# A change to a kernel

A Trainium2 kernel in Tile. Each change is traced through the code before it is run; then its result is given, and at the end why.

## The inputs

From the reference program:

~~~python
D_MODEL = 1024
BATCH = 1
SEQ = 1024
DEPTH = 2
N_CONV_LAYERS = DEPTH // 2
N_ATTN_LAYERS = DEPTH - N_CONV_LAYERS
N_HEADS = 8
HEAD_DIM = D_MODEL // (2 * N_HEADS)
V_HEAD_DIM = 2 * HEAD_DIM
CONV_WIDTH = 31
FFN_CONV_WIDTH = 3
D_FF = ((8 * D_MODEL // 3 + 255) // 256) * 256
N_BUCKETS = 32
MAX_DISTANCE = 128
MAX_EXACT = N_BUCKETS // 2
Q_BLOCK = 128
EPS = 1e-6
kernel_name = "yoco_conformer_diffattn_hybrid"
_drawn_inputs = setup_inputs
def setup_inputs(seed: int = 0) -> dict:
    key = jax.random.key(seed)
    ks = jax.random.split(key, 25)
    f32 = jnp.float32
    def nrm(k, shape, s):
        return jax.random.normal(k, shape, f32) * s
    D, F, H, A, Bn = D_MODEL, D_FF, N_HEADS, N_CONV_LAYERS, N_ATTN_LAYERS
    return {
        "x": nrm(ks[0], (BATCH, SEQ, D), 1.0),
        "c": nrm(ks[1], (BATCH, D), 1.0),
        "mod_w": nrm(ks[2], (DEPTH, D, 6 * D), D ** -0.5),
        "mod_b": nrm(ks[3], (DEPTH, 6 * D), 0.02),
        "norm_g": 1.0 + nrm(ks[4], (DEPTH, 4, D), 0.05),
        "cm_w1": nrm(ks[5], (A, D, 2 * D), D ** -0.5),
        "cm_b1": nrm(ks[6], (A, 2 * D), 0.02),
        "cm_dw": nrm(ks[7], (A, CONV_WIDTH, D), CONV_WIDTH ** -0.5),
        "cm_dwb": nrm(ks[8], (A, D), 0.02),
        "cm_ln_g": 1.0 + nrm(ks[9], (A, D), 0.05),
        "cm_ln_b": nrm(ks[10], (A, D), 0.02),
        "cm_w2": nrm(ks[11], (A, D, D), D ** -0.5),
        "cm_b2": nrm(ks[12], (A, D), 0.02),
        "kv_norm_g": 1.0 + nrm(ks[13], (D,), 0.05),
        "w_k": nrm(ks[14], (D, H * 2 * HEAD_DIM), D ** -0.5),
        "w_v": nrm(ks[15], (D, H * V_HEAD_DIM), D ** -0.5),
        "w_q": nrm(ks[16], (Bn, D, H * 2 * HEAD_DIM), D ** -0.5),
        "lam": nrm(ks[17], (Bn, 4, HEAD_DIM), 0.1),
        "subln_g": 1.0 + nrm(ks[18], (Bn, V_HEAD_DIM), 0.05),
        "w_o": nrm(ks[19], (Bn, H * V_HEAD_DIM, D), (H * V_HEAD_DIM) ** -0.5),
        "rel_bias": nrm(ks[20], (N_BUCKETS, H), 0.5),
        "ffn_w_in": nrm(ks[21], (DEPTH, D, 2 * F), D ** -0.5),
        "ffn_dw": nrm(ks[22], (DEPTH, FFN_CONV_WIDTH, 2 * F), FFN_CONV_WIDTH ** -0.5),
        "ffn_dwb": nrm(ks[23], (DEPTH, 2 * F), 0.02),
        "ffn_w_out": nrm(ks[24], (DEPTH, F, D), F ** -0.5),
    }
def setup_inputs(seed=0):
    import zlib
    import numpy as np
    out = dict(_drawn_inputs(seed))
    spreads = {}
    factors = {'cm_b1': 4.677, 'cm_ln_b': 3.483, 'lam': 3.822, 'ffn_dwb': 3.51}
    for name, (base, spread) in spreads.items():
        noise = np.random.default_rng([zlib.crc32(name.encode()), seed]).standard_normal(out[name].shape)
        drawn = base * np.exp(spread * noise) if base else spread * noise
        out[name] = __import__('jax').numpy.asarray(drawn.astype(out[name].dtype))
    for name, factor in factors.items():
        out[name] = (out[name] * factor).astype(out[name].dtype)
    return out
~~~

## The kernel

This version passes the check below. Parts that the changes do not touch are left out, as marked.

~~~python
import itertools
import math
from contextlib import ExitStack
import numpy as np
import concourse.bass as bass
import concourse.tile as tile
from concourse import mybir
from concourse.masks import make_identity
from concourse._compat import with_exitstack
F32 = mybir.dt.float32
F32R = mybir.dt.float32r
I32 = mybir.dt.int32
# ... lines 13 to 15 left out
P = 128
S = 1024
# ... lines 18 to 21 left out
NH = 8
HD = 64
F = 2816
FC = F // P
# ... lines 26 to 33 left out
NHT = 8
NDG = 2
NXT = 2
NTAP = 3
NSG = 1
TA, TB = 7, 0
P1, P2, P3, P4 = 1, 1, 0.7, 1
BPOS = [6]
BMID = 4
GPOS = 2
XB = 0
SQA, SQB = 0, 8
NCB, CBE = 44, 60
MB = 10
AE, BE = 52, 52
FBN, WOP = 54, 6
ZB0 = 2
GW = 384
PARTS = [(0, 8), (8, 16), (16, 22)]
PARTS_LAST = [(0, 6), (6, 12), (12, 18), (18, 22)]
COLS = {}
NCOL0 = 2 * 6 * 8 + 2 * 4 * 8
_n = 0
for _name, _w in [("modb", 2 * 6 * 8), ("normg", 2 * 4 * 8), ("kvg", 8), ("b1", 16), ("dw", CW * 8),
                  ("dwb", 8), ("lng", 8), ("lnb", 8), ("fdw", 2 * 3 * 44), ("fdwb", 2 * 44), ("subg", 1)]:
# ... lines 59 to 69 stand in the diff
BSRC = {1: (0, 0), 2: (0, 1), 3: (1, 1)}
TSRC = {5: (0, 0), 4: (0, 1), 7: (1, 0), 6: (1, 1)}
ASRC = {1: 0, 7: 1, 2: 2, 4: 3, 5: 4, 6: 5, 3: 6}
def interleave(main, *others):
    state = [[g, n, a, b, 0] for g, n, a, b in others]
    step = 0
    for _ in main:
        step += 1
        for st in state:
            g, n, a, b, done = st
            want = n if step >= b else int(n * max(0, step - a) / (b - a))
            while st[4] < want:
                if next(g, "end") == "end":
                    st[4] = 10 ** 9
                else:
                    st[4] += 1
    for st in state:
        for _ in st[0]:
            pass
def drain(g):
    for _ in g:
        pass
@with_exitstack
def trunk(ctx: ExitStack, tc: tile.TileContext, x, mw, cols, grow, w1, w2, wk, wv, wq, wo, win, wout, relb, onehot, lamr, out):
    nc = tc.nc
    V, A, G, T = nc.vector, nc.scalar, nc.gpsimd, nc.tensor
    dma = nc.sync.dma_start
    PSUM = bass.MemoryType.PSUM
    cst = ctx.enter_context(tc.tile_pool(name="cst", bufs=1))
    dr = ctx.enter_context(tc.tile_pool(name="dr", bufs=1, space=bass.MemoryType.DRAM))
    hT = ctx.enter_context(tc.tile_pool(name="hT", bufs=NHT))
    front = ExitStack()
    fc = front.enter_context(tc.tile_pool(name="fc", bufs=1))
    wp = front.enter_context(tc.tile_pool(name="wp", bufs=NW))
    big = front.enter_context(tc.tile_pool(name="big", bufs=1))
    pu = front.enter_context(tc.tile_pool(name="pu", bufs=2, space=PSUM))
    py = front.enter_context(tc.tile_pool(name="py", bufs=4, space=PSUM))
    pm = front.enter_context(tc.tile_pool(name="pm", bufs=2, space=PSUM))
    uid = [0]
    def nm(s):
        uid[0] += 1
        return f"{s}_{uid[0]}"
# ... lines 112 to 118 left out
        return pool.tile([P, 512], F32, tag=tag, name=nm(name or "P" + tag))
# ... lines 120 to 122 left out
    G.memset(ones, 1.0)
    crow = fc.tile([P, D], F32, name="crow")
    dma(out=crow, in_=grow[1].broadcast_to([P, D]))
    sv0 = cst.tile([P, NCOL0], F32, name="sv0")
    dma(out=sv0, in_=cols[:, 0:NCOL0])
# ... lines 128 to 149 left out
    def wsplit(src, mk=None):
        raw = wp.tile([P, 1024], F32, tag="raw", bufs=NRAW, name=nm("raw"))
        dma(out=raw, in_=src)
        plan["debt"] += plan["pool"]
        e = V
        if plan["debt"] >= 1.0:
            plan["debt"] -= 1.0
            e = G
        if mk is not None:
# ... lines 159 to 172 left out
    def hpair():
        return hT.tile([P, 512], F32R, tag="h", name=nm("hT")), hT.tile([P, 512], F32R, tag="l", name=nm("hT"))
# ... lines 175 to 185 left out
    def tokmm(act, wsrc, nh, evac, rows_in_turn=False, post=None):
# ... lines 187 to 196 left out
        if rows_in_turn:
            ws = [wsplit(wsrc(nh, pr)) for pr in range(n // 2)]
            for t in range(NT):
# ... lines 200 to 202 left out
                if post is not None:
# ... lines 204 to 206 left out
        for pr in range(n // 2):
            w = wsplit(wsrc(nh, pr))
            for f in (2 * pr, 2 * pr + 1):
# ... lines 210 to 214 left out
        if post is not None:
# ... lines 216 to 222 left out
    ALL = slice(0, D)
    def halfcols(nh):
        return slice(nh * 512, (nh + 1) * 512)
# ... lines 226 to 231 left out
    def transposing(xn, res, *outs, keep=None):
        for k in range(KC):
            ps = pbank(pm, "m")
            for t in range(NT):
                T.transpose(ps[:, t * P:(t + 1) * P], xn[t][:, k * P:(k + 1) * P], ident)
            for r, (mk, scale, shift) in zip(res, outs):
                hf = s2('hf')
                if shift is None:
                    A.activation(hf, ps, AF.Copy, scale=scale[:, k:k + 1])
                else:
                    A.activation(hf, ps, AF.Identity, bias=shift[:, k:k + 1], scale=scale[:, k:k + 1])
                if keep is not None:
                    dma(out=keep[k // 2][:, (k % 2) * 512:(k % 2 + 1) * 512], in_=hf)
                hi, lo = mk()
                V.tensor_copy(hi, hf)
                V.tensor_tensor(out=lo, in0=hf, in1=hi.bitcast(F32), op=ALU.subtract)
                r.append((hi, lo))
            yield
    def transposed(xn, mk, scale, shift):
        res = []
        drain(transposing(xn, [res], (mk, scale, shift)))
# ... lines 253 to 264 left out
    def load_late(y, src):
        xt = s4()
        G.tensor_copy(xt[0:1, 0:1], y[0:1, 0:1])
        dma(out=xt, in_=src)
# ... lines 269 to 288 left out
        dma(out=raw, in_=mw[l, v, k])
# ... lines 290 to 301 left out
    def mod_scale(l, v, g, r):
        yield from mod_col(l, v, r)
        mod_gain(l, g, r)
    def gate_row(l, v, g, r, gdr=None):
        m = sm(8)
        yield from mod_col(l, v, m)
        V.tensor_tensor(out=m, in0=m, in1=col("normg", (l * 4 + g) * 8, 8), op=ALU.mult)
        if gdr is None:
            gdr = dr.tile([1, D], F32, name=nm("gdr"))
        dma(out=gdr[0].rearrange("(k p) -> p k", p=P), in_=m)
        if r is not None:
            dma(out=r, in_=gdr.broadcast_to([P, D]))
# ... lines 314 to 317 left out
    def chain(*gs):
        for g in gs:
            yield from g
    xd = [[dr.tile([P, D], F32, name=f"xd{i}_{t}") for t in range(2 * NT)] for i in range(3)]
    def ffn(l, half, hT, y, gn, ss2, parts=PARTS, last=None):
        def wsrc(part):
            return lambda nh, pr: wout[l, nh, (part[0] // 2) + pr]
        for ip, part in enumerate(parts):
            gts = []
            for i in range(*part):
                ts = []
                for ch in (i, i + FC):
                    ps = pbank(pu, "u")
                    featmm(ps, [wsplit(win[l, ch])], hT)
# ... lines 332 to 352 left out
            for nh in range(2):
                def evac(t, nh, ps):
                    sl = slice(nh * 512, (nh + 1) * 512)
# ... lines 356 to 359 left out
                def post(t, nh):
                    gated(y, t, nh, gn, ss2, G if last and nh == 1 else None)
# ... lines 362 to 364 left out
                yield from tokmm(gts, wsrc(part), nh, evac, last is not None and nh == 1 and end, post if end else None)
    def alongside(f, g):
# ... lines 367 to 372 left out
        drain(g)
    ENDSETS = [[0, 1], [2, 3]]
    def glu(cv, half, c, psa, psg):
# ... lines 376 to 378 left out
        if half == 0:
            G.memset(u[:, 0:HIST], 0.0)
# ... lines 381 to 386 left out
    def conv(cv, c, u, res, csum, ntap, pool, tag):
# ... lines 388 to 402 left out
        if c == 1:
            G.tensor_tensor(out=csum, in0=res[0], in1=acc, op=ALU.add)
        elif c > 1:
            G.tensor_tensor(out=csum, in0=csum, in1=acc, op=ALU.add)
        yield
    def lnorm_stats(cs_, csum, npool, out):
# ... lines 409 to 411 left out
        for k in range(KC):
            V.scalar_tensor_tensor(out=cs_[k], in0=psm, scalar=-1.0 / D, in1=cs_[k], op0=ALU.mult, op1=ALU.add)
            if k < npool:
                sq = csum if k == 0 else s2()
                A.activation(sq, cs_[k], AF.Square)
                if k > 0:
                    G.tensor_tensor(out=csum, in0=csum, in1=sq, op=ALU.add)
# ... lines 419 to 431 left out
    def lnorm_silu(cs_, y, mk, res, pool=()):
        for k in range(KC):
            (G if k in pool else V).tensor_tensor(out=cs_[k], in0=cs_[k], in1=y, op=ALU.mult)
# ... lines 435 to 441 left out
    s_m0, sh_m0, s_f0, sh_f0, s_m1, sh_m1, s_f1, sh_f1 = [c8(f"mod{n}") for n in range(8)]
# ... lines 443 to 457 left out
    cv_open = ExitStack()
    cv = cv_open.enter_context(tc.tile_pool(name="cv", bufs=1))
# ... lines 460 to 472 left out
    trA = transposing(load_x(0), [hTs[0]], (hpair, s_m0, sh_m0))
# ... lines 474 to 497 left out
    for c in range(KC):
# ... lines 499 to 503 left out
        if mm is not None:
            nxt.append(glu(cv, 0, c + 2, *mm))
        drain(g)
        if c == XB:
            drain(transposing(load_x(1), [hTs[1]], (gpair, s_m0, sh_m0)))
# ... lines 509 to 512 left out
    dma(out=b2, in_=grow[0].broadcast_to([P, D]))
    def w2_half(half, zs, between=(), also=iter(())):
# ... lines 515 to 520 left out
        for nh in range(2):
            for _ in tokmm(zs, lambda nh, pr: w2[nh, pr], nh, evac, post=post):
# ... lines 523 to 525 left out
            if nh == 0:
                drain(between)
        return residual(y, ss2, half, lambda t: x[t], lambda t: xd[0][t])
    rA = []
    drain(lnorm_stats(cA, sumA, SQA, rA))
    zA = []
    drain(lnorm_silu(cA, rA[0], hpair, zA, (2, 5, 7)))
    w1_b(BMID)
    drain(gate_row(0, 2, 1, gn_m0))
    xn = w2_half(0, zA, chain(mod_scale(0, 4, 2, s_f0), mod_col(0, 3, sh_f0)))
    w1_b(8)
    hA = transposed(xn, hpair, s_f0, sh_f0)
    cB, rB = [], []
    sumB = cv.tile([P, 512], F32, tag='csum', name='sumB')
    def conv_b():
        for c in range(KC):
            yield from conv(cv, c, us[c], cB, sumB, TB, pm, "m")
        yield from lnorm_stats(cB, sumB, SQB, rB)
    yA, ssA = ytiles("yf"), sm(8)
    f = ffn(0, 0, hA, yA, gn_f0, ssA)
    interleave(itertools.islice(f, 60), (conv_b(), NCB, 0, CBE),
               (chain(gate_row(0, 5, 3, gn_f0), mod_scale(1, 1, 0, s_m1), mod_col(1, 0, sh_m1)), 24, MB, 60))
    zB = []
    alongside(f, lnorm_silu(cB, rB[0], gpair, zB))
    xnA = residual(yA, ssA, 0, lambda t: xd[0][t], lambda t: xd[1][t])
    qd = [[dr.tile([P, 2, 512], F32, name=f"qd{h}_{half}") for half in range(2)] for h in range(NH)]
    kd = [dr.tile([P, 2, S], F32, name=f"kd{h}") for h in range(NH)]
    vd = [dr.tile([NT, P, 2, D], F32, name=f"vd{half}") for half in range(2)]
    od = [[dr.tile([P, 512], F32, name=f"od{h}_{half}") for half in range(2)] for h in range(NH)]
    rbt = cst.tile([P, NH], F32, name="rbt")
    G.memset(rbt, 0.0)
    G.memset(rbt[32:64, :], NEG)
    dma(out=rbt[0:32, :], in_=relb)
    zcol = cst.tile([P, 1], F32, name="zcol")
    G.memset(zcol, 0.0)
    gd = []
    def strips():
        oh = s4()
        dma(out=oh[:, 0:GW], in_=onehot)
        for h in range(NH):
# ... lines 566 to 568 left out
            T.matmul(ps[:, 0:GW], lhsT=lh[:, 0:P], rhs=oh[:, 0:GW], start=True, stop=True)
            st = s2()
            V.tensor_copy(st[:, 0:GW], ps[:, 0:GW])
            V.tensor_scalar(st[:, 0:GW], st[:, 0:GW], st[:, 0:1], None, op0=ALU.subtract)
            g = dr.tile([P * GW], F32, name=f"gd{h}")
            dma(out=g.rearrange("(p w) -> p w", w=GW), in_=st[:, 0:GW])
            gd.append(g)
            yield
    def qkv(half, hq, hkv, also_q=iter(()), also_v=iter(())):
        def stored(ps, scale, dst):
            hl = big.tile([P, 1024], F32R, tag="yf", bufs=4, name=nm("hl"))
            hi, lo = hl[:, 0:512], hl[:, 512:1024]
            if scale is None:
                A.copy(hi, ps)
                V.tensor_tensor(out=lo, in0=ps, in1=hi.bitcast(F32), op=ALU.subtract)
            else:
                A.activation(hi, ps, AF.Copy, scale=scale)
                V.scalar_tensor_tensor(out=lo, in0=ps, scalar=scale, in1=hi.bitcast(F32), op0=ALU.mult, op1=ALU.subtract)
            dma(out=dst, in_=hl.bitcast(F32).rearrange("p (l t) -> p l t", l=2))
        for h in range(NH):
            next(also_q, None)
            ps = pbank(pu, "u")
            featmm(ps, [wsplit(wq[h])], hq)
            stored(ps, 0.125, qd[h][half])
        for h in range(NH):
            ps = pbank(pu, "u")
            featmm(ps, [wsplit(wk[h])], hkv)
            stored(ps, None, kd[h][:, :, half * 512:(half + 1) * 512])
        def evac(t, nh, ps):
            sl = slice(nh * 512, (nh + 1) * 512)
            stored(ps, None, vd[half][t][:, :, sl])
        for nh in range(2):
            for _ in tokmm(hkv, lambda nh, pr: wv[nh, pr], nh, evac):
                next(also_v, None)
        drain(also_v)
    def two_heads(xn):
        res = [], []
        return transposing(xn, res, (hpair, s_m1, sh_m1), (gpair, col("kvg", 0, 8), None)), *res
    trA, hqA, hkvA = two_heads(xnA)
    hB_in = w2_half(1, zB, also=trA)
    cv_open.close()
    plan['pool'] = P2
    hB = []
    qkv(0, hqA, hkvA, strips(), transposing(hB_in, [hB], (hpair, s_f0, sh_f0)))
    lmt = s4()
    dma(out=lmt[:, 0:256], in_=lamr.broadcast_to([P, 256]))
# ... lines 615 to 620 left out
    V.tensor_reduce(l2, prod[:, 0:128].rearrange("p (a d) -> p a d", a=2), AX.X, ALU.add)
# ... lines 622 to 624 left out
    def attn(at, half, ssq):
        nkb_all = (half + 1) * NT
        pend = []
        for h in range(NH):
            K = at.tile([P, 2, 512], F32R, tag="K", name=nm("K"))
            Vh = [at.tile([P, NT, P], F32R, tag=f"V{hl}", name=nm("V")) for hl in range(2)]
            BT = at.tile([P, 256], F32, tag="BT", name=nm("BT"))
            for hl in range(2):
                dma(out=K.bitcast(F32)[hl * 64:(hl + 1) * 64], in_=kd[h][:, hl, 0:512].rearrange("(c d) t -> d c t", c=2))
                dma(out=Vh[hl].bitcast(F32), in_=vd[0][:, :, hl, h * P:(h + 1) * P].rearrange("k p e -> p k e"))
            skew = gd[h][P - 1:P - 1 + P * (GW - 1)].rearrange("(p w) -> p w", w=GW - 1)
            dma(out=BT, in_=skew[:, 0:256])
            for pr in range(2):
                at_a = []
                Q = at.tile([P, 2, 2, 256], F32R, tag="Q", name=nm("Q"))
                for hl in range(2):
                    for dup in range(2):
                        dma(out=Q.bitcast(F32)[dup * 64:(dup + 1) * 64, :, hl, :],
                            in_=qd[h][half][:, hl, pr * 256:(pr + 1) * 256].rearrange("(c d) t -> d c t", c=2))
                for tq in range(2):
                    if tq == 1 and pend:
                        pend.pop()()
                    tl = 2 * pr + tq
# ... lines 648 to 659 left out
                    for c in range(2):
# ... lines 661 to 663 left out
                        for a, b in segs:
                            ps = pbank(pm, "m", "Psc")
                            for hl in range(2):
                                T.matmul(ps[:, 0:b - a], lhsT=Q[:, c, hl, tq * P:(tq + 1) * P], rhs=K[:, c, a:b],
# ... lines 668 to 682 left out
                        V.tensor_reduce(mx[:, c:c + 1], mxc[:, 0:nm_], AX.X, ALU.max, negate=True)
# ... lines 684 to 692 left out
                nkb = half * NT + 2 * pr + 2
                po = pbank(pm, "m", "Pav")
                for g0 in range(0, nkb, 4):
                    g1 = min(g0 + 4, nkb)
                    ah = at.tile([P, 4, 256], F32R, tag="ah", name=nm("ah"))
                    al = at.tile([P, 4, 256], F32R, tag="al", name=nm("al"))
                    for tq in range(2):
                        ge = min(g1, nkb - 1 + tq)
                        n = ge - g0
                        sl = slice(tq * P, (tq + 1) * P)
# ... lines 703 to 708 left out
                        if ge < g1:
                            G.memset(ah.bitcast(F32)[:, n:n + 1, sl], 0.0)
                            G.memset(al.bitcast(F32)[:, n:n + 1, sl], 0.0)
# ... lines 712 to 716 left out
                o = at.tile([P, 256], F32, tag='o', name=nm('o'))
                A.copy(o, po[:, 0:256])
                dma(out=od[h][half][:, pr * 256:(pr + 1) * 256], in_=o)
                sq = at.tile([P, 256], F32, tag='sq', name=nm('sq'))
                A.activation(sq, po[:, 0:256], AF.Square)
                def sums(h=h, pr=pr, sq=sq):
# ... lines 723 to 726 left out
                    i = h * NT + 2 * pr
# ... lines 728 to 733 left out
    def wo_norm(ssq):
        V.tensor_scalar(ssq, ssq, 1.0 / (2 * HD), EPS, op0=ALU.mult, op1=ALU.add)
# ... lines 736 to 739 left out
    def wo_pre(half, yn, mk, act):
        for h in range(NH):
            if h % 2 == 0:
                o2 = big.tile([P, 1024], F32, tag="ym", bufs=4, name=nm("o2"))
                for i in range(2):
                    dma(out=o2[:, i * 512:(i + 1) * 512], in_=od[h + i][half])
            o = o2[:, (h % 2) * 512:(h % 2 + 1) * 512]
            dg = s2("dg")
            diagonals(dg, yn[:, h * NT:(h + 1) * NT])
            ps = pbank(pm, "m")
            T.matmul(ps, lhsT=ones, rhs=dg, start=True, stop=True)
            V.scalar_tensor_tensor(out=o, in0=o, scalar=subg, in1=ps, op0=ALU.mult, op1=ALU.mult)
            hi, lo = mk()
            split(hi, lo, o)
            act.append((hi, lo))
            yield
    def wo_half(half, act, gn, also=iter(())):
        y, ss2 = ytiles("ym"), sm(8)
        def evac(t, nh, ps):
            A.copy(y[t][:, halfcols(nh)], ps)
        def post(t, nh):
            gated(y, t, nh, gn, ss2)
        for nh in range(2):
            for _ in tokmm(act, lambda nh, pr: wo[nh, pr], nh, evac, post=post):
                if nh == 1:
                    next(also, None)
                    next(also, None)
        drain(also)
# ... lines 768 to 774 stand in the diff
    def blocks(t):
        return t.rearrange("p (k two j) -> p two k j", two=2, j=P)
    def sums_t(j, u, v, st):
        dma(out=u, in_=wout[1, 0, j])
        dma(out=v, in_=wout[1, 1, j])
        yield
        u0, u1, v0, v1 = u[:, 0:512], u[:, 512:1024], v[:, 0:512], v[:, 512:1024]
        for o, a, b in ((u0, v0, u0), (v0, v1, v0), (v1, v1, u0), (u1, u1, v1)):
            G.tensor_tensor(out=o, in0=a, in1=b, op=ALU.subtract)
            yield
        st(ftd[j][0], u)
        st(ftd[j][1], v)
# ... lines 787 to 792 stand in the diff
        yield
        G.tensor_tensor(out=y0, in0=x0, in1=y0, op=ALU.subtract)
        yield
# ... lines 796 to 805 stand in the diff
        held = []
        def st(out, in_):
            held.append((out, in_))
        def flush(n):
            while len(held) > n:
                o, i = held.pop(0)
                dma(out=o, in_=i)
        for j in js:
            g = sums_t(j, p4(), p4(), st)
            next(g)
            flush(0)
            yield
            yield from g
        for q in qs:
            x = p4()
            dma(out=x, in_=win[1, q])
            g = sums_s(q, x, p4(), pre_.tile([P, 512], F32, tag="p2", bufs=NPRE // 2, name=nm("p2")), st)
            next(g)
            flush(0)
# ... lines 825 to 831 stand in the diff
    gn_m1 = grow_tile()
    plan['pool'] = P3
# ... lines 834 to 849 stand in the diff
    ab = att.enter_context(tc.tile_pool(name="ab", bufs=1, reuse_waits="tile"))
    psc = att.enter_context(tc.tile_pool(name="psc", bufs=2, space=PSUM, reuse_waits="tile"))
    ptr = att.enter_context(tc.tile_pool(name="ptr", bufs=1, space=PSUM, reuse_waits="tile"))
    pav = att.enter_context(tc.tile_pool(name="pav", bufs=1, space=PSUM, reuse_waits="tile"))
    pf = att.enter_context(tc.tile_pool(name="pf", bufs=1, space=PSUM, reuse_waits="tile"))
# ... lines 855 to 865 stand in the diff
    def bsm(n):
        return back.tile([P, n], F32, tag=f"sm{n}", bufs=6, name=nm("sm"))
    def bank(name="P"):
        return bpool[0].tile([P, 512], F32, tag="b", bufs=8, name=nm(name))
    def bnewton(v, n):
        y, t = bsm(n), bsm(n)
        return newton(v, y, t)
    def brms(ss, n):
        V.tensor_scalar(ss, ss, 1.0 / D, EPS, op0=ALU.mult, op1=ALU.add)
        return bnewton(ss, n)
    bplan = {"pool": 0.0, "debt": 0.0}
    def eng():
        bplan["debt"] += bplan["pool"]
        if bplan["debt"] >= 1.0:
            bplan["debt"] -= 1.0
            return G
        return V
    def split_by(hi, lo, src, e):
        A.copy(hi, src)
        e.tensor_tensor(out=lo, in0=src, in1=hi.bitcast(F32), op=ALU.subtract)
    def loaded(src, mk, e=None):
        r = b2k("raw")
        dma(out=r, in_=src)
        pr = mk()
        split_by(*pr, r, e or eng())
        return pr
    def bsquare(src, acc):
        junk = back.tile([P, 1024], mybir.dt.bfloat16, tag="s", bufs=NSS, name=nm("junk"))
        A.activation(junk[:, 0:src.shape[1]], src, AF.Square, accum_out=acc)
    H = {p: [] for p in range(1, 8)}
    H[1], H[2] = hA[0::2], hA[1::2]
    v4 = lambda t: t.rearrange("p (k j) -> p k j", j=P)
    fdx = [dr.tile([P, D], F32, name=f"fdx{q}") for q in range(FC)]
    class First:
        def __init__(self):
            self.u, self.pairs, self.raws = 0, {}, {}
        def load(self, q):
            if q < FC:
                x = b4k("rx")
                dma(out=x, in_=win[1, q])
                self.raws[q] = x
        def prep(self, q, e=None):
            if q >= FC:
                return
            x = self.raws[q]
            for i in range(2):
                hi, lo = wpair()
                src = blocks(x)[:, i]
                split_by(v4(hi), v4(lo), src, e or G)
# ... lines 915 to 921 stand in the diff
            self.u += 1
            if q >= FC:
                return
            if i == 0:
                self.ps, self.x = mk(), b4k("X")
            hi, lo = self.pairs.pop((q, i))
            ps = self.ps
            for j in range(4):
                ah, al = H[1 + i][j]
                w, v = hi[:, j * P:(j + 1) * P], lo[:, j * P:(j + 1) * P]
                T.matmul(ps, lhsT=w, rhs=ah, start=(i == 0 and j == 0), stop=False, skip_group_check=True)
                T.matmul(ps, lhsT=w, rhs=al, start=False, stop=False, skip_group_check=True)
                T.matmul(ps, lhsT=v, rhs=ah, start=False, stop=(j == 3), skip_group_check=True)
            A.copy(self.x[:, (1 - i) * 512:(2 - i) * 512], ps)
            if i == 1:
                store(fdx[q], self.x)
    first = First()
    bg = []
    waiting = []
    now = [None]
    def store(out, in_, steps=1):
        if now[0] is None:
            dma(out=out, in_=in_)
        else:
            waiting.append((now[0] + steps, out, in_))
    def stores(step):
        now[0] = step
        due = [w for w in waiting if step is None or w[0] <= step]
        waiting[:] = [w for w in waiting if step is not None and w[0] > step]
        for _, o, i in due:
            dma(out=o, in_=i)
    def tick(n=1):
        for _ in range(n):
            while bg and next(bg[0], "end") == "end":
                bg.pop(0)
    NTL = NH * NT
# ... lines 958 to 983 stand in the diff
            for half in range(2):
                dma(out=Vh[hl].bitcast(F32)[:, half * NT:(half + 1) * NT, :],
                    in_=vd[half][:, :, hl, h * P:(h + 1) * P].rearrange("k p e -> p k e"))
        VV[h] = Vh
    def scores(i, c):
        h, tl = divmod(i, NT)
        n = (NT + tl + 1) * P
        K, Q = KQ[h]
        ps = psc.tile([P, 1024], F32, tag="sc", name=nm("Psc"))
        for a, b in ((0, 512), (512, max(n, 768))):
            for hl in range(2):
                T.matmul(ps[:, a:b], lhsT=Q[c][:, hl * 512 + tl * P:hl * 512 + (tl + 1) * P], rhs=K[c][:, a:b],
                         start=(hl == 0), stop=(hl == 1))
        SC[i, c] = ps
    def maxima(i):
        h, tl = divmod(i, NT)
        n = (NT + tl + 1) * P
        mx = bsm(2)
        for c in range(2):
            p = ab.tile([P, 1024], F32, tag=f"p{c}", bufs=4 - 2 * c, name=nm("p"))
            V.tensor_tensor_reduce(out=p[:, 0:n], in0=SC.pop((i, c))[:, 0:n], in1=BW[h % 2][:, 1024 - n:1024], scale=-1.0,
                                   scalar=3e38, op0=ALU.add, op1=ALU.min, accum_out=mx[:, c:c + 1])
            PT[i, c] = p
        MX[i] = mx, bsm(1)
    def exps(i):
        n = (NT + i % NT + 1) * P
        mx, r1 = MX[i]
        for c in range(2):
            p = PT[i, c]
            A.activation(p[:, 0:n], p[:, 0:n], AF.Exp, bias=mx[:, c:c + 1], scale=-1.0,
                         accum_out=r0[:, i:i + 1] if c == 0 else r1)
    def difference(i):
        n = (NT + i % NT + 1) * P
        mx, r1 = MX.pop(i)
        V.reciprocal(r1, r1)
        V.scalar_tensor_tensor(out=r1, in0=r0[:, i:i + 1], scalar=neglam, in1=r1, op0=ALU.mult, op1=ALU.mult)
        p, p1 = PT[i, 0], PT.pop((i, 1))
        V.scalar_tensor_tensor(out=p[:, 0:n], in0=p1[:, 0:n], scalar=r1, in1=p[:, 0:n], op0=ALU.mult, op1=ALU.add)
    def turned(i):
        h, tl = divmod(i, NT)
        pr, tq = divmod(tl, 2)
        ah, al = AV[pr]
        nb = NT + tl + 1
        pt = ptr.tile([P, 1024], F32, tag="tr", name=nm("Ptr"))
        p = PT.pop((i, 0))
        for kb in range(nb):
            T.transpose(pt[:, kb * P:(kb + 1) * P], p[:, kb * P:(kb + 1) * P], ident)
        A.copy(ah[:, 0:nb, tq * P:(tq + 1) * P], v4(pt[:, 0:nb * P]))
        TR[i] = pt
    def turned_lo(i):
        h, tl = divmod(i, NT)
        pr, tq = divmod(tl, 2)
        nb = NT + tl + 1
        ah, al = AV[pr]
        sl = slice(tq * P, (tq + 1) * P)
        V.tensor_tensor(out=al[:, 0:nb, sl], in0=v4(TR.pop(i)[:, 0:nb * P]), in1=ah.bitcast(F32)[:, 0:nb, sl], op=ALU.subtract)
    def values(h, pr):
        ah, al = AV[pr]
        nkb = NT + 2 * pr + 2
        po = pav.tile([P, 512], F32, tag="av", name=nm("Pav"))
        Vh = VV[h]
        for kb in range(nkb):
            T.matmul(po[:, 0:256], lhsT=Vh[0][:, kb, :], rhs=ah[:, kb, :], start=(kb == 0), stop=False, skip_group_check=True)
            T.matmul(po[:, 0:256], lhsT=Vh[0][:, kb, :], rhs=al[:, kb, :], start=False, stop=False, skip_group_check=True)
# ... lines 1048 to 1054 stand in the diff
    def squares(po, sq):
        for t in range(2):
            T.matmul(po[:, 256 + t:257 + t], lhsT=sq[:, t * P:(t + 1) * P], rhs=ones[:, 0:1], start=True, stop=True,
                     skip_group_check=True)
    def fbank():
        return pf.tile([P, 512], F32, tag="f", name=nm("Pf"))
    def more(i):
        if i < 4 or i > 32 or i % 2 == 1:
            one_more(fbank)
        tick(2)
    def one_more(mk):
        first.unit(mk)
        if first.u % 2 == 0:
            q = first.u // 2
            if q < FC:
                first.load(q + 1)
                first.prep(q)
# ... lines 1072 to 1078 stand in the diff
    first.load(1)
    first.prep(0)
    bg.append(first.sums(0))
    pairs = {}
    for i in range(NTL + 5):
        if i % NT == 1 and i // NT + 1 < NH:
            load_kq(i // NT + 1)
        if i % NT == 0 and i < NTL:
            load_v(i // NT)
        stores(i)
        if i < NTL:
            maxima(i)
        if 0 <= i - 2 < NTL:
            turned(i - 2)
        if i < NTL:
            exps(i)
        if i + 1 < NTL:
            scores(i + 1, 0)
            scores(i + 1, 1)
        t = i - 3
        if i % 2 == 0 and 0 <= t < NTL:
            pairs[t] = values(t // NT, (t % NT) // 2)
        if t - 1 in pairs:
            squares(*pairs[t - 1])
        more(i)
        if 0 <= i - 2 < NTL:
            turned_lo(i - 2)
        if 0 <= i - 1 < NTL:
            difference(i - 1)
        if t - 1 in pairs:
            V.tensor_copy(ss[:, t - 2:t], pairs.pop(t - 1)[0][:, 256:258])
    stores(None)
    v = bsm(NTL)
    V.scalar_tensor_tensor(out=v, in0=r0, scalar=2.0 * HD * EPS, in1=r0, op0=ALU.mult, op1=ALU.mult)
    V.tensor_tensor(out=v, in0=ss, in1=v, op=ALU.add)
# ... lines 1114 to 1119 stand in the diff
    def row_pair(src):
        res = []
        for nh in range(2):
            t = w2k("gn")
            dma(out=t, in_=src[:, nh * 512:(nh + 1) * 512].broadcast_to([P, 512]))
            res.append(t)
        return res
    def bresidual(y, ts, ss2, n2, xin, xout, norm=True):
        n = len(ts)
        ss = bsm(n)
        V.tensor_tensor(out=ss, in0=ss2[:, ts[0]:ts[0] + n], in1=ss2[:, n2 + ts[0]:n2 + ts[0] + n], op=ALU.add)
        r = brms(ss, n)
        yield
        s1 = bsm(n)
        for i, t in enumerate(ts):
            for nh in range(2):
                xt = b2k("xt")
                dma(out=xt, in_=xin(t)[:, halfcols(nh)])
                a = y[t][:, halfcols(nh)]
                V.scalar_tensor_tensor(out=a, in0=a, scalar=r[:, i:i + 1], in1=xt, op0=ALU.mult, op1=ALU.add)
                if not norm:
                    dma(out=xout(t)[:, halfcols(nh)], in_=a)
            if norm:
                dma(out=xout(t), in_=y[t])
                bsquare(y[t], s1[:, i:i + 1])
# ... lines 1145 to 1150 left out
    gn = b4k("gn")
    dma(out=gn, in_=gd_m1.broadcast_to([P, D]))
    act = []
    def wo_act():
        h = len(act)
        o, dg = b2k("o"), b2k("dg")
        dma(out=o, in_=od[h][1])
# ... lines 1158 to 1163 left out
    y, ss2 = [b4k("y") for _ in range(NT)], bsm(8)
    def wo_weights(nh, pr):
        raw = b4k("wo")
        dma(out=raw, in_=wo[nh, pr])
        res = [wpair(), wpair()]
        for i in range(2):
            split_by(*res[i], raw[:, i * 512:(i + 1) * 512], G if i else V)
# ... lines 1171 to 1185 left out
    for nh in range(2):
        ps = [bank("Py") for _ in range(NT)]
        for pr in range(4 if nh == 0 else 2):
            w = wo_weights(nh, pr)
            for f in range(2):
                if len(act) < NH:
                    wo_act()
                for t in range(NT):
                    wo_mm(ps, t, 2 * pr + f, w[f])
# ... lines 1195 to 1198 left out
    w = [wo_weights(1, pr) for pr in (2, 3)]
# ... lines 1200 to 1206 left out
    for ts in ((0, 1), (2, 3)):
        one_more(bank)
        one_more(bank)
        drain(bresidual(y, ts, ss2, NT, lambda t: xd[1][NT + t], lambda t: xd[2][NT + t]))
    def bsub(o, a, b, e=None):
        (e or V).tensor_tensor(out=o, in0=a, in1=b, op=ALU.subtract)
    for kp in range(4):
        z = b4k("Z")
        dma(out=z, in_=hfd[kp])
        z1, z2 = z[:, 0:512], z[:, 512:1024]
        zz = [b2k("zz"), b2k("zz")]
        for two in range(2):
            k = 2 * kp + two
            ps = bank("Pt")
            for t in range(NT):
                T.transpose(ps[:, t * P:(t + 1) * P], y[t][:, k * P:(k + 1) * P], ident)
            A.activation(zz[two], ps, AF.Identity, bias=sh_f1[:, k:k + 1], scale=s_f1[:, k:k + 1])
        def put(i, src):
            pr = opair()
            split_by(*pr, src, V)
            H[i].append(pr)
        bsub(z1, zz[0], z1)
        bsub(zz[0], zz[1], zz[0])
        put(3, zz[1])
        bsub(zz[1], zz[1], z1)
        put(6, zz[1])
        bsub(z2, z2, zz[1])
        put(5, z1)
        put(7, zz[0])
        put(4, z2)
        for _ in range(3):
            one_more(bank)
        tick(2)
    while first.u < 2 * FC:
# ... lines 1241 to 1246 stand in the diff
        dma(out=dst[0][:, 0:512], in_=g0[:, 0:512])
        dma(out=dst[1], in_=g1)
        a, b = b2k("S"), b2k("S")
        G.tensor_tensor(out=a, in0=g0[:, 512:1024], in1=g1[:, 512:1024], op=ALU.add)
        yield
        bsub(b, a, g0[:, 0:512], G)
        yield
        bsub(g0[:, 512:1024], g0[:, 0:512], g0[:, 512:1024], G)
        dma(out=dst[0][:, 512:1024], in_=g0[:, 512:1024])
        yield
        c = b2k("S")
        bsub(c, g1[:, 0:512], b, G)
        for i, t in enumerate((a, b, c)):
            dma(out=dst[2 + i], in_=t)
    G0 = {}
    def ffn_done(q, X, Y):
        ts = []
        for ch, src in ((q, X), (q + FC, Y)):
            w = [col("fdw", (3 + j) * 44 + ch) for j in range(3)]
            t = b4k("tap")
            A.activation(t, src, AF.Identity, bias=col("fdwb", 44 + ch), scale=w[2])
            yield
            V.scalar_tensor_tensor(out=t[:, 1:], in0=src[:, 0:1023], scalar=w[1], in1=t[:, 1:], op0=ALU.mult, op1=ALU.add)
            yield
            V.scalar_tensor_tensor(out=t[:, 2:], in0=src[:, 0:1022], scalar=w[0], in1=t[:, 2:], op0=ALU.mult, op1=ALU.add)
            yield
            ts.append(t)
        tg, tv = ts
        A.activation(tg, tg, AF.Silu)
        yield
        V.tensor_tensor(out=tv, in0=tg, in1=tv, op=ALU.mult)
        yield
        if q % 2 == 0:
            G0[q] = tv
        else:
            yield from prep_s(G0.pop(q - 1), tv, fad[q // 2])
    steps = [(q + d, p) for q in range(FC + 1) for d, p in ((0, 6), (-1, 4), (0, 5), (0, 7), (0, 3)) if 0 <= q + d < FC]
    srcs, prs, outs, banks = {}, {}, {}, {}
    made = 0
# ... lines 1286 to 1294 stand in the diff
            outs[q] = [x, None]
        hi, lo = wpair()
        split_by(v4(hi), v4(lo), srcs[q][p], V)
        prs[q, p] = hi, lo
    for at_, (q, p) in enumerate(steps):
        while made < min(at_ + 1 + LA, len(steps)):
            fprep(*steps[made])
            made += 1
        hi, lo = prs.pop((q, p))
        X, Y = outs[q]
        if p == 6:
            banks[q, 0] = bank("Pf")
            Y = outs[q][1] = b4k("Y")
        elif p == 7:
            banks[q, 1] = bank("Pg")
        ps = banks[q, p in (7, 4)]
        for j in range(4):
            ah, al = H[p][j]
            w, v = hi[:, j * P:(j + 1) * P], lo[:, j * P:(j + 1) * P]
            T.matmul(ps, lhsT=w, rhs=ah, start=(p in (6, 7) and j == 0), stop=False, skip_group_check=True)
            T.matmul(ps, lhsT=w, rhs=al, start=False, stop=False, skip_group_check=True)
            T.matmul(ps, lhsT=v, rhs=ah, start=False, stop=(j == 3), skip_group_check=True)
        Y0, Y1 = Y[:, 0:512], Y[:, 512:1024]
        if p == 6:
            V.tensor_tensor(out=Y0, in0=ps, in1=X[:, 512:1024], op=ALU.add)
        elif p == 5:
            V.tensor_tensor(out=Y1, in0=ps, in1=X[:, 512:1024], op=ALU.add)
        elif p == 3:
            V.tensor_tensor(out=X[:, 512:1024], in0=ps, in1=X[:, 512:1024], op=ALU.add)
        elif p == 7:
            V.tensor_tensor(out=Y1, in0=ps, in1=Y1, op=ALU.add)
        else:
            V.tensor_tensor(out=Y0, in0=ps, in1=Y0, op=ALU.add)
            bg.append(ffn_done(q, X, Y))
# ... lines 1329 to 1338 left out
    def pre(t, nh):
# ... lines 1340 to 1343 left out
    def fin(t, nh):
        bg.append(pre(t, nh))
# ... lines 1346 to 1352 left out
    n, late = FC // 2, 6
# ... lines 1354 to 1371 left out
    def tevac(p, t, ps):
        o, a, f = EV[p]
        if a is None:
# ... lines 1375 to 1377 left out
        if f is not None:
# ... lines 1379 to 1381 left out
    for p in TOK:
# ... lines 1383 to 1386 left out
        for j in range(jm):
            if (p, j) == (TOK[0], n - 1 - LAT):
                while bg:
                    tick()
                gn = row_pair(gd_f1)
                y += [b4k("y") for _ in range(8)]
# ... lines 1393 to 1409 left out
def _tables():
    d = 255 - np.arange(GW)
# ... lines 1412 to 1415 left out
    oh = np.zeros((P, GW), np.float32)
    oh[bucket[d >= 0], np.arange(GW)[d >= 0]] = 1.0
# ... lines 1418 to 1422 left out
def kernel(**inputs):
    import concourse.bacc as _bacc
    from concourse.bass_utils import run_bass_kernel_spmd as _run
# ... lines 1426 to 1437 left out
    arrays = {
# ... lines 1439 to 1448 left out
        "win": np.stack([feat(w) for w in i["ffn_w_in"]]),
# ... lines 1450 to 1461 left out
    return r.results[0]["out_0_dram"].reshape(1, S, D)
~~~

## The check

Each version is built for the chip and then run in the instruction-level simulator with its race detector on. The run must end, and the outputs must be finite and agree with the reference within bounds. A version can fail by a data race, a semaphore race, a deadlock, NaN or inf, wrong values, a read of memory that it has not written, or a refusal by the build. The simulator fills memory that was never written with NaN and refuses most reads of bytes that still belong to an earlier tile. Tile gives a tile its slot at its first write; tiles of one tag take their slots in the order in which the code first writes them, while other ready work may be reordered; a deadlock over slots is found when the kernel is built. The race detector takes semaphore waits and drains, with what follows from them, as order. Queue order serves between TensorE's matmuls and transposes, except in the row-tile case below; on another engine it does not order a compute instruction's write after an earlier compute instruction's read, whatever the distance. It also counts as data races, when nothing orders them, two engines on one PSUM bank and 32-partition quadrant, reads included; two matmuls from different row tiles of one tiling mode into one bank and quadrant; and two Pool instructions in which different Q7 cores both read or both write the same 16 partitions, the cores being counted from each operand's start partition. A wait on an engine's compute instruction covers its earlier compute instructions. Most reads of SBUF or PSUM bytes last written under another tensor's name are refused, padding included.

## Change 1, to the kernel above

~~~diff
--- before.py
+++ after.py
@@ -59,11 +59,12 @@
     COLS[_name] = _n
     _n += _w
 NCOL = _n
-NWS, NSS, NQ, NHS = 12, 6, 13, 40
+NWS, NSS, NQ, NKQ, NHS = 10, 6, 6, 8, 40
 LA = 5
 LAT = 4
 NPRE = 4
 QS = 10
+LIVE = range(1, FC, 2)
 TOK = (1, 6, 2, 5, 3, 7, 4)
 BANK = {1: 0, 2: 0, 6: 1, 5: 2, 3: 2, 7: 3, 4: 3}
 OPEN = (1, 6, 5, 7)
@@ -768,7 +769,8 @@
         return residual(y, ss2, half, lambda t: xd[1][t], lambda t: xd[2][t])
     subg = cst.tile([P, 1], F32, name="subg")
     V.tensor_scalar(subg, col("subg"), 1.0 - LINIT, None, op0=ALU.mult)
-    at = front.enter_context(tc.tile_pool(name="at", bufs=1))
+    first_half = front.enter_context(ExitStack())
+    at = first_half.enter_context(tc.tile_pool(name="at", bufs=1))
     ftd = [[dr.tile([P, D], F32, name=f"ftd{j}_{i}") for i in range(2)] for j in range(FC // 2)]
     sxd, syd = [[dr.tile([P, D], F32, name=f"{n}{q}") for q in range(FC)] for n in ("sxd", "syd")]
     s1d = [dr.tile([P, 512], F32, name=f"s1d{q}") for q in range(FC)]
@@ -787,6 +789,12 @@
     def sums_s(q, x, y, s, st):
         dma(out=y, in_=win[1, q + FC])
         yield
+        yield from four_sums(x, y, s)
+        st(sxd[q], x)
+        st(syd[q], y)
+        st(s1d[q], s)
+        yield
+    def four_sums(x, y, s):
         (x0, x1), (y0, y1) = [[blocks(t)[:, i] for i in range(2)] for t in (x, y)]
         s_ = s.rearrange("p (k j) -> p k j", j=P)
         G.tensor_tensor(out=s_, in0=y0, in1=y1, op=ALU.add)
@@ -796,10 +804,6 @@
         G.tensor_tensor(out=x0, in0=s_, in1=x0, op=ALU.subtract)
         yield
         G.tensor_tensor(out=x1, in0=x1, in1=x0, op=ALU.subtract)
-        st(sxd[q], x)
-        st(syd[q], y)
-        st(s1d[q], s)
-        yield
     def front_sums(js, qs):
         def p4():
             return pre_.tile([P, 1024], F32, tag="p4", bufs=NPRE, name=nm("p4"))
@@ -825,7 +829,8 @@
             yield
             yield from g
         flush(0)
-    pre_ = front.enter_context(tc.tile_pool(name="pre", bufs=1))
+    fq = [q for q in range(QS, FC) if q not in LIVE]
+    pre_ = first_half.enter_context(tc.tile_pool(name="pre", bufs=1))
     gd_m1, gd_f1 = [dr.tile([1, D], F32, name=f"gdrow{n}") for n in range(2)]
     yB, ssB = ytiles("yf"), sm(8)
     ssqA = at.tile([P, NH * NT], F32, tag="ssq", name="ssqA")
@@ -834,16 +839,40 @@
     f = ffn(0, 1, hB, yB, gn_f0, ssB)
     interleave(itertools.islice(f, 60), (attn(at, 0, ssqA), NAT, 0, AE),
                (chain(gate_row(1, 2, 1, gn_m1, gd_m1), mod_scale(1, 4, 2, s_f1), mod_col(1, 3, sh_f1),
-                       gate_row(1, 5, 3, None, gd_f1)), 32, 0, 60), (front_sums(range(FC // 2), range(QS, FC)), 5 * (FC // 2) + 6 * (FC - QS), 0, 60))
+                       gate_row(1, 5, 3, None, gd_f1)), 32, 0, 60), (front_sums(range(FC // 2), fq), 5 * (FC // 2) + 6 * len(fq), 0, 60))
     ynA = wo_norm(ssqA)
     actA = []
     alongside(f, wo_pre(0, ynA, gpair, actA))
     xnB = residual(yB, ssB, 1, lambda t: xd[0][t], lambda t: xd[1][t])
     trB, hqB, hkvB = two_heads(xnB)
     xnA = wo_half(0, actA, gn_m1, trB)
+    first_half.close()
+    kqp = ctx.enter_context(tc.tile_pool(name="kqp", bufs=1, side="right", reuse_waits="tile"))
+    strips_ = ctx.enter_context(ExitStack())
+    bwp = strips_.enter_context(tc.tile_pool(name="bwp", bufs=1, side="right", reuse_waits="tile"))
+    KQ = {}
+    BW = [bwp.tile([P, 1024], F32, name=f"BW{i}") for i in range(2)]
+    for b in BW:
+        G.memset(b[:, 0:768], 0.0)
+    def kq_tile():
+        return kqp.tile([P, 1024], F32R, tag="kq", bufs=NKQ, name=nm("kq"))
+    def load_kq(h):
+        K = [kq_tile(), kq_tile()]
+        Q = [kq_tile(), kq_tile()]
+        for c in range(2):
+            rows = slice(c * HD, (c + 1) * HD)
+            for i in range(2):
+                dma(out=Q[c].bitcast(F32)[i * HD:(i + 1) * HD, :], in_=qd[h][1][rows].rearrange("p l t -> p (l t)"))
+                dma(out=K[c].bitcast(F32)[i * HD:(i + 1) * HD, :], in_=kd[h][rows, i, :])
+        skew = gd[h][P - 1:P - 1 + P * (GW - 1)].rearrange("(p w) -> p w", w=GW - 1)
+        dma(out=BW[h % 2][:, 768:1024], in_=skew[:, 0:256])
+        KQ[h] = K, Q
+    def then_kq(g):
+        load_kq(0)
+        yield from g
     hA = []
     hfd = [dr.tile([P, D], F32, name=f"hfd{j}") for j in range(4)]
-    qkv(1, hqB, hkvB, also_v=transposing(xnA, [hA], (hpair, s_f1, sh_f1), keep=hfd))
+    qkv(1, hqB, hkvB, also_v=then_kq(transposing(xnA, [hA], (hpair, s_f1, sh_f1), keep=hfd)))
     front.close()
     back = ctx.enter_context(tc.tile_pool(name="back", bufs=1, reuse_waits="tile"))
     att = ExitStack()
@@ -855,11 +884,21 @@
     opool, bpool = [None], [None]
     def b2k(name="s"):
         return back.tile([P, 512], F32, tag="s", bufs=NSS, name=nm(name))
+    nq = [None]
     def b4k(name="q", dt=F32):
+        if nq[0] is not None:
+            nq[0] += 1
+            if nq[0] % (NQ + NKQ) >= NQ:
+                return kqp.tile([P, 1024], dt, tag="kq", bufs=NKQ, name=nm(name))
         return back.tile([P, 1024], dt, tag="q", bufs=NQ, name=nm(name))
     def w2k(name="w", dt=F32):
         return back.tile([P, 512], dt, tag="w", bufs=NWS, name=nm(name))
+    nw = [None]
     def wpair():
+        if nw[0] is not None:
+            nw[0] += 1
+            if nw[0] % (NWS // 2 + NHT) >= NWS // 2:
+                return hpair()
         return w2k("wh", F32R), w2k("wl", F32R)
     def opair():
         return [opool[0].tile([P, 512], F32R, tag="o", bufs=NHS, name=nm("op")) for _ in range(2)]
@@ -915,7 +954,7 @@
                 self.pairs[q, i] = hi, lo
         def sums(self, q):
             x = self.raws.pop(q)
-            if q < QS:
+            if q < QS and q not in LIVE:
                 yield from sums_s(q, x, b4k("ry"), b2k("S"), lambda o, i: store(o, i, 2))
         def unit(self, mk):
             q, i = divmod(self.u, 2)
@@ -958,26 +997,12 @@
     r0 = ab.tile([P, NTL], F32, name="r0")
     subs = back.tile([P, 1], F32, name="subs")
     V.tensor_scalar(subs, subg, math.sqrt(2.0 * HD), None, op0=ALU.mult)
-    BW = [ab.tile([P, 1024], F32, name=f"BW{i}") for i in range(2)]
-    for b in BW:
-        G.memset(b[:, 0:768], 0.0)
-    KQ, VV, SC, PT, MX, TR = {}, {}, {}, {}, {}, {}
+    VV, SC, PT, MX, TR = {}, {}, {}, {}, {}
     AV = [[ab.tile([P, 6 + 2 * pr, 256], F32R, name=f"a{k}{pr}") for k in range(2)] for pr in range(2)]
     for pr in range(2):
         for a in AV[pr]:
             G.memset(a.bitcast(F32)[:, 5 + 2 * pr, 0:P], 0.0)
     ss = ab.tile([P, NTL], F32, name="ss")
-    def load_kq(h):
-        K = [b4k("K", F32R), b4k("K", F32R)]
-        Q = [b4k("Q", F32R), b4k("Q", F32R)]
-        for c in range(2):
-            rows = slice(c * HD, (c + 1) * HD)
-            for i in range(2):
-                dma(out=Q[c].bitcast(F32)[i * HD:(i + 1) * HD, :], in_=qd[h][1][rows].rearrange("p l t -> p (l t)"))
-                dma(out=K[c].bitcast(F32)[i * HD:(i + 1) * HD, :], in_=kd[h][rows, i, :])
-        skew = gd[h][P - 1:P - 1 + P * (GW - 1)].rearrange("(p w) -> p w", w=GW - 1)
-        dma(out=BW[h % 2][:, 768:1024], in_=skew[:, 0:256])
-        KQ[h] = K, Q
     def load_v(h):
         Vh = [ab.tile([P, 8, P], F32R, tag=f"V{hl}", bufs=2, name=nm("V")) for hl in range(2)]
         for hl in range(2):
@@ -1048,7 +1073,7 @@
             T.matmul(po[:, 0:256], lhsT=Vh[1][:, kb, :], rhs=ah[:, kb, :], start=False, stop=(kb == nkb - 1), skip_group_check=True)
         o = b2k("o")
         A.copy(o[:, 0:256], po[:, 0:256])
-        store(od[h][1][:, pr * 256:(pr + 1) * 256], o[:, 0:256])
+        store(od[h][1][:, pr * 256:(pr + 1) * 256], o[:, 0:256], 2)
         sq = b2k("sq")
         A.activation(sq[:, 0:256], po[:, 0:256], AF.Square)
         return po, sq
@@ -1072,7 +1097,6 @@
                 bg.append(first.sums(q))
     inorder = tc.manual_schedule()
     inorder.__enter__()
-    load_kq(0)
     first.load(0)
     scores(0, 0)
     scores(0, 1)
@@ -1114,6 +1138,8 @@
     yn = bnewton(v, NTL)
     inorder.__exit__(None, None, None)
     att.close()
+    strips_.close()
+    nq[0] = NQ - 1
     opool[0] = ctx.enter_context(tc.tile_pool(name="op", bufs=1, reuse_waits="tile"))
     bpool[0] = ctx.enter_context(tc.tile_pool(name="bp", bufs=1, space=PSUM, reuse_waits="tile"))
     bplan["pool"] = 0.4
@@ -1241,6 +1267,7 @@
         one_more(bank)
     while bg:
         tick()
+    nw[0] = -1
     fad = [[dr.tile([P, D], F32, name=f"fad{j}_{i}") for i in range(2)]
            + [dr.tile([P, 512], F32, name=f"fad{j}_{i}") for i in range(2, 5)] for j in range(FC // 2)]
     def prep_s(g0, g1, dst):
@@ -1286,9 +1313,14 @@
     def fprep(q, p):
         if p == 6:
             X, Y, S = b4k("sx"), b4k("sy"), b2k("S1")
-            dma(out=X, in_=sxd[q])
-            dma(out=S, in_=s1d[q])
-            dma(out=Y, in_=syd[q])
+            if q in LIVE:
+                dma(out=Y, in_=win[1, q + FC])
+                dma(out=X, in_=win[1, q])
+                drain(four_sums(X, Y, S))
+            else:
+                dma(out=X, in_=sxd[q])
+                dma(out=S, in_=s1d[q])
+                dma(out=Y, in_=syd[q])
             srcs[q] = {6: blocks(X)[:, 0], 3: blocks(X)[:, 1], 7: blocks(Y)[:, 0], 4: blocks(Y)[:, 1], 5: v4(S)}
             x = b4k("X")
             dma(out=x, in_=fdx[q])
~~~

### Trace

1. The hunks in order.
- Constants: `NWS` 12 to 10, `NQ` 13 to 6, new `NKQ` = 8, new `LIVE` = 1, 3, ..., 21.
- `at` and `pre_` move into `first_half`, a stack nested in `front`.
- `four_sums` is split out of `sums_s`, and the three `st` calls follow it.
- `fq` = 10, 12, ..., 20 replaces `range(QS, FC)` in `front_sums` and in its count.
- After `wo_half(0, ...)`: `first_half.close()`, new pools `kqp` and `bwp` with `side="right"`, `BW` with its memsets, `load_kq` on tag "kq", and `load_kq(0)` inside `qkv(1, ...)` through `then_kq`.
- `b4k` alternates between "q" and "kq" once `nq[0]` is set; `wpair` borrows `hpair` once `nw[0]` is set.
- `First.sums` skips `LIVE`.
- The `od` store is delayed by 2 steps instead of 1.
- `strips_.close()` and `nq[0] = NQ - 1` after `att.close()`; `nw[0] = -1` before the FFN steps.
- `fprep` loads raw weights and runs `four_sums` for q in `LIVE`.

2. Who writes `sxd`, `syd`, `s1d` for each q that `fprep` reads? The else branch runs for even q. `First.sums` writes q = 0, 2, 4, 6, 8, and `front_sums` writes 10 to 20. All eleven are covered. For odd q, X comes from `win[1, q]` and Y from `win[1, q + FC]`, the sources `sums_s` uses, with the same arithmetic and layout. `S` is written whole through `s_` before any read.

3. Does the split lose stores? `front_sums` resumes each generator with `yield from g`, then `flush(0)` issues what is held. `tick` pops a generator only at "end". `interleave` drains every side generator at its close, so a count that is off by a yield changes timing only. For skipped q, `self.raws.pop(q)` still runs, after `prep(q)` has read the entry.

4. Does `load_kq(0)` read DRAM before it is written? In `qkv` the first `next(also_v, None)` comes inside the `tokmm` loop, after both loops `stored(ps, 0.125, qd[h][half])` and `stored(ps, None, kd[h][:, :, half * 512:(half + 1) * 512])`. So `qd[0][1]` and columns 512 to 1024 of `kd[0]` are written earlier in program order, and columns 0 to 512 came from `qkv(0, ...)`. `gd[0]` was appended by `strips()`, advanced eight times in `qkv(0, ...)`. The Trainium skill, "DMA: Bandwidth & Descriptors", warns that one queue does not order a reading DMA after a writing one; these are DRAM pool tiles, and Tile places the completion wait.

5. Are K, Q and BW fully written? Each of K[c] and Q[c] gets partitions 0 to 64 and 64 to 128, 1024 columns. `BW[h % 2]` gets 0 to 768 from the memset and 768 to 1024 from `skew`. `maxima` reads `1024 - n:1024` with n from 640 to 1024, inside written bytes. The two memsets are SBUF writes on Pool to different tiles, and both pools carry `reuse_waits="tile"` for bytes taken over from `at` and `pre_`.

6. Is `at` read after `first_half.close()`? `ssqA` is used by `attn` and `wo_norm`; `ynA` is consumed by `wo_pre`, which `alongside` drains. All precede the close. The tail of `wo_norm` is left out.

7. Slots of "kq" in attention. Head 0 holds four of 8. `load_kq(h + 1)` runs at i = 4h + 1. At i = 1 head 1 takes slots 4 to 7. At i = 5 head 2 needs head 0's slots, whose last reader is `scores(3, ·)`, issued at i = 2. At i = 25 head 7 takes head 5's, last read at i = 22. No cycle forms.

8. Slots of "q" = 6 in attention, now without K and Q. Users are "rx", "X" and "ry". Before the loop: rx0, rx1. The first tick allocates ry0. `more` fires at i = 0, 1, 2, 3, then odd i. i = 0: X0. i = 1: store of X0 queued for step 2, rx2 loaded, five live. i = 2: X0 stored, X1 takes the sixth. `sums(0)` has five yields and ends by i = 2, with its stores issued at step 4. i = 3: rx3 is the seventh and can take X0's slot or rx1's, whose readers in `prep(1)` were traced at i = 1. i = 5: X2, with rx0 and ry0 stored at step 4. Later trips are slower, one q per four steps, holding about rx(q), ry(q), rx(q+1), X(q). Even under strict rotation rx3 would need rx0, freed by a store at step 4 on the same sync queue; the language of the pool is a free pool, and X0 is free by then, which settles it.

9. The delayed `od` store. `values` at i = 4 has t = 1; `o` is stored at step 6 and the next `o` is written at i = 6 after `stores(6)`. The last is t = 31 at i = 34, stored at step 36, the final trip. Live "s" tiles are o, sq and S, under 6 in all. The read in `wo_act` follows `stores(None)`.

10. "w" = 10 in attention. `prep` takes four tiles per q, released by the two units of that q, so at most eight are live. After attention `wo_weights(1, 2)` and `wo_weights(1, 3)` hold eight at once, and a prepared q of `First` may hold four more: 12 against 10. Tile gives slots at first write. The prepared pairs are read by `one_more`; if those matmuls come after the wo matmuls, a cycle might form. Units run at i = 0 to 3, odd i 5 to 31 (14), and 33 to 36: 22 units, so `prep(11)` has been traced and its four tiles are live when attention ends. The wo loop then needs four: eight in all, if `First` still holds its four. At `w = [wo_weights(1, pr) for pr in (2, 3)]` the demand is 4 + 8 = 12 if `First` still holds four, which equals the old `NWS` exactly.

11. Does anything break that? The printed `one_more(bank)` calls come after lines 1200 to 1206, which are left out, as are 1195 to 1198. The manual schedule has ended, and ready work may be reordered. The First matmuls depend on `bank()`, tag "b", whose tiles are first written in code order, and on a `b4k("X")`. With ten slots and four of them still held by `First`, pr 2 gets four and pr 3 gets two. Pr 3's second pair then waits for release of pr 2's tiles, whose readers are matmuls for all four t into banks already held. Those matmuls need only pr 2's weights, but they accumulate in token order: t = 0 with pr 3's second pair precedes t = 1 with pr 2 in code. Different banks carry no data dependency, so the scheduler may run pr 2 for every t first and free four slots. The deciding lines are not printed.

12. `b4k` after attention. `nq` goes 6 on the first call, so eight calls use "kq", then six use "q": 14 slots against the old 13. Same shape, and the K and Q tiles are dead. The later demand of eight "y" tiles spreads over both tags. Order of release differs per tag, and the alternation, 14 calls long, fixes only the tag, not the slot.

13. `wpair` borrowing `hpair`. `H[1]` and `H[2]` are `hA`, eight pairs filling `NHT` = 8. Their last readers are `First.unit`, finished by `while first.u < 2 * FC` before `nw[0] = -1`. Steps use p in 3 to 7 only. The cycle is 5 "w" pairs, then 8 "h"/"l" pairs; `LA` = 5 holds six pairs, spread over both.

14. Space. Attention trades 7 "q" slots (28 KiB) and 2 "w" slots (4 KiB) for 8 "kq" slots (32 KiB): unchanged. During `qkv(1, ...)` 40 KiB is added against `at` (about 23 KiB) and `pre_` (20 KiB), both closed.

15. Weighing. No read of unwritten bytes and no unordered access follows from the printed lines. The riskiest new access is `load_kq(0)` reading `kd[0]` inside `qkv`, closed by `next(also_v, None)` standing after the `stored` loops. The open risk is a slot deadlock on "w" or "q", possible but not shown. The forecast is a pass.

Verdict before the run: it passes the check (chance of passing: 62 in 100).

### Result

The version passed the check.

## Why change 1 passed

A near version deadlocked:

~~~text
DeadlockException: Deadlock detected!
Tile ry_2502_13293 (needed by I-13295, InstDMACopy from kernel.py::790) is waiting for a slot of tag 'q' of pool 'back' (bufs=5); all of that tag's slots are held by X_2489_13225, rx_2446_13074, rx_2476_13183, rx_2497_13283, ry_2464_13135.
If the tiles on a line above must be live at the same time, raise bufs= for their tag or give some of them another tag.
  line 1485, in kernel: with tile.TileContext(nc) as tc:
~~~

From that version to this one:

~~~diff
--- before.py
+++ after.py
@@ -60,5 +60,5 @@
     _n += _w
 NCOL = _n
-NWS, NSS, NQ, NKQ, NHS = 12, 6, 5, 8, 40
+NWS, NSS, NQ, NKQ, NHS = 10, 6, 6, 8, 40
 LA = 5
 LAT = 4
@@ -894,5 +894,10 @@
     def w2k(name="w", dt=F32):
         return back.tile([P, 512], dt, tag="w", bufs=NWS, name=nm(name))
+    nw = [None]
     def wpair():
+        if nw[0] is not None:
+            nw[0] += 1
+            if nw[0] % (NWS // 2 + NHT) >= NWS // 2:
+                return hpair()
         return w2k("wh", F32R), w2k("wl", F32R)
     def opair():
@@ -1263,4 +1268,5 @@
     while bg:
         tick()
+    nw[0] = -1
     fad = [[dr.tile([P, D], F32, name=f"fad{j}_{i}") for i in range(2)]
            + [dr.tile([P, 512], F32, name=f"fad{j}_{i}") for i in range(2, 5)] for j in range(FC // 2)]
~~~

The tightest place is tag "q" of pool `back` during attention, inside `tc.manual_schedule()`. With K and Q moved to "kq", the tag serves only "rx", "ry" and "X" until `nq[0]` is set after `att.close()`. The rule comes from the code and the message: a tile gets a slot at its first write, and in this ordered stretch a slot freed only by a store issued later on the same queue as that first write cannot serve it.

`more(i)` runs a unit at i = 0 to 3, at odd i, and from 33 on. At i = 3, `first.load(3)` and `first.prep(2)` run, then `tick(2)` starts `first.sums(2)`, whose first act is `dma(out=y, in_=win[1, q + FC])` into a new "ry". Still held then: rx0 and ry0 (stores queued with `store(o, i, 2)` at i = 2, due at step 4), X1 (store due at step 4), rx2 and rx3. That is five tiles, and ry2 is the sixth.

The near version had `NQ` = 5, and its message shows this set: a "ry" tile waits on tag 'q' with bufs=5, held by one X, three rx and one ry. Counting the `nm` calls from `first.load(0)` names them: rx_2446 is rx0, ry_2464 is ry0, rx_2476 is rx2, X_2489 is X1, rx_2497 is rx3, and the waiting ry_2502 is ry2. The stores that free rx0, ry0, X1 and rx2 are issued after that load on the same sync queue, and rx3 is first read by `prep(3)` at i = 7, so the build found the cycle and gave no program. `NQ` = 6 supplies the sixth slot.

On a chip. No chip run of this version is shown, and a pass in the simulator leaves that open.

The trace in hindsight. Step 8 watched the deciding tag but stopped at rx3 and missed ry2, written in the same trip: six live, no spare; its appeal to the free pool agrees with the message, where rx0 still holds a slot while the later rx1 and X0 hold none. Step 10 counts rightly 22 units and four tiles per q, but its demand of 12 at `wo_weights(1, pr)` rests on left-out lines. Step 9 holds. Steps 6 and 11 rested on left-out lines; step 11 guessed at reordering. The pass settles the "w" doubt at `NWS` = 10 and the space doubt, in the build.

To carry over. When a change lowers `bufs` of a tag used under `tc.manual_schedule()` with deferred stores, count the live tiles trip by trip through the densest trips, including tiles that a background generator first writes in the same trip, and, where the waiting first write is on the same queue as the stores, free a slot that a deferred store reads only at the step where that store is issued.
